# A change to a kernel

A Trainium2 kernel in raw Bass. Each change is traced through the code before it is run; then its result is given, and at the end why.

## The inputs

From the reference program:

~~~python
D_MODEL = 1024
BATCH = 1
SEQ = 256
DEPTH = 1
D_MIX = D_MODEL
D_S5 = D_MIX // 2
S5_GROUP = 16
N_S5_GROUPS = D_S5 // S5_GROUP
S5_STATE = 64
D_GDN = D_MIX - D_S5
GDN_HEAD_DIM = 128
N_GDN_HEADS = D_GDN // GDN_HEAD_DIM
CONV_WIDTH = 4
CHUNK = 64
D_IN = D_S5 + 4 * D_GDN + 2 * N_GDN_HEADS
N_EXPERT_GROUPS = 4
EXPERTS_PER_GROUP = 8
N_EXPERTS = N_EXPERT_GROUPS * EXPERTS_PER_GROUP
TOP_K_IN_GROUP = 2
D_EXPERT = D_MODEL // 4
N_MOD = 6
EPS = 1e-6
DEPTH_2 = 4
N_MIXERS = 3
N_A = (DEPTH_2 + 2) // 3
N_B = (DEPTH_2 + 1) // 3
N_C = DEPTH_2 // 3
D_FF = 2816
NEG_INF = -1e30
HEADS_A = 16
HEAD_DIM_A = D_MODEL // HEADS_A
LEFT_CHUNKS = 8
BAND = (LEFT_CHUNKS + 1) * CHUNK
REL_CLIP = 128
GMLP_CHUNK = 128
D_GATE = D_MODEL
GMLP_GROUPS = 8
GMLP_GROUP_DIM = D_GATE // GMLP_GROUPS
HEADS_C = 8
HEAD_DIM_C = D_MODEL // (2 * HEADS_C)
Q_BLOCK = 128
_drawn_inputs = setup_inputs
def setup_inputs(seed=0):
    out = dict(first_inputs(seed))
    for name, value in second_inputs(seed + 1).items():
        if name != "x":
            out[name + "_2"] = value
    return out
def setup_inputs(seed=0):
    import zlib
    import numpy as np
    out = dict(_drawn_inputs(seed))
    spreads = {}
    factors = {'norm1_g': 3.311,
     'lam_re': 64.0,
     's5_b_re': 4.045,
     's5_b_im': 2.887,
     's5_c_re': 3.217,
     's5_c_im': 3.653,
     'b_glu': 41.285,
     'gdn_norm_g': 3.7,
     'b_ln_g_2': 3.595,
     'b_ln_b_2': 3.162,
     'c_lambda_2': 2.888,
     'norm2_g': 5.974}
    for name, (base, spread) in spreads.items():
        noise = np.random.default_rng([zlib.crc32(name.encode()), seed]).standard_normal(out[name].shape)
        drawn = base * np.exp(spread * noise) if base else spread * noise
        out[name] = jnp.asarray(drawn.astype(out[name].dtype))
    for name, factor in factors.items():
        out[name] = (out[name] * factor).astype(out[name].dtype)
    return out
~~~

## The kernel

This version passes the check below. Parts that the changes do not touch are left out, as marked.

~~~python
import math
from contextlib import ExitStack
import numpy as np
import concourse.bass as bass
from concourse import mybir
F32 = mybir.dt.float32
F32R = mybir.dt.float32r
I32 = mybir.dt.int32
ALU = mybir.AluOpType
ACT = mybir.ActivationFunctionType
AX = mybir.AxisListType.X
P = 128
D = 1024
T = 256
KD = D // P
# ... lines 16 to 26 left out
CS5 = D_S5 // P
# ... lines 28 to 31 left out
S5_TILES = 16
# ... lines 33 to 35 left out
COLS = {}
def _cols(spec):
    at = 0
# ... lines 39 to 42 left out
NCOLS = _cols([("lam_re", 16), ("lam_im", 16), ("log_step", 16), ("s5_d", CS5), ("b_glu", CS5),
               ("conv_w", 12 * CONV), ("norm1", KD), ("norm2", KD), ("gdn_g", 1),
               ("subln", 1), ("c", KD), ("dt_bias", TH), ("a_log", TH), ("lam_c", 4), ("b_ada", 4 * KD), ("ln_g", KD), ("ln_b", KD),
               ("c_re", S5_TILES * 32), ("c_im", S5_TILES * 32)])
MATS = {name: i for i, name in enumerate(["ident", "upto", "ones", "flip"] + [f"level{k}" for k in range(LEVELS)])}
def constants():
# ... lines 49 to 56 left out
    k1 = np.arange(T)
    dist = np.abs(q[:, None] + P - k1).astype(np.float32)
    barred = k1 >= ((q[:, None] + P) // 64 + 1) * 64
    alibi = np.where(barred, np.float32(-1e30), -slopes[:, None, None] * dist)
    alibi = np.repeat(alibi, 2, 0).transpose(1, 0, 2)
    shift = [8 * ((g + 1 + d) % N_GROUPS) for d in range(N_GROUPS) for g in range(N_GROUPS)]
# ... lines 63 to 69 stand in the diff
    def __init__(self):
        self.base = {}
        self.order = {}
        self.at = [0, 0, 0]
    def add(self, name, *counts):
        self.base[name] = tuple(self.at)
        self.at = [a + n for a, n in zip(self.at, counts)]
    def add_order(self, name, slots):
        self.order[name] = tuple(slots)
        self.add(name, *(self.order[name].count(s) for s in range(3)))
# ... lines 80 to 83 left out
PLAN.add_order("w_in", (0, 1) * 5)
PLAN.add("w_glu", 0, 0, 1)
# ... lines 86 to 162 left out
def build(nc, a, out):
    ctx = ExitStack()
    sems = {}
    def S(name):
        if name not in sems:
            sems[name] = ctx.enter_context(nc.semaphore(name))
        return sems[name]
    def sb(name, shape, dt=F32):
        return ctx.enter_context(nc.sbuf_tensor(name, shape, dt))
    with ctx:
# ... lines 173 to 184 left out
        act_f = sb("act_f", [P, KD, T])
# ... lines 186 to 191 left out
        gain_row = sb("gain_row", [P, D])[:]
# ... lines 193 to 201 left out
        small = sb("small", [P, 640])
        half = sb("half", [P, 8])
# ... lines 204 to 206 left out
        arena = sb("arena", [P, 16384])
# ... lines 208 to 218 left out
        psum = ctx.enter_context(nc.psum_tensor("psum", [P, 8, 512], F32))
# ... lines 220 to 223 left out
        def col(name, k=0, n=1):
            at = COLS[name][0] + k
            return cols[:, at:at + n]
# ... lines 227 to 236 left out
        def load(sp, s, n, src):
# ... lines 238 to 240 left out
            sp.dma_start(raw[s][:, :k * src.shape[2]].rearrange("p (k n) -> p k n", k=k), src).then_inc(raw_loaded[s], 16)
# ... lines 242 to 246 left out
        def split_lo(dve, s, n):
            dve.wait_ge(hi_ready[s], n + 1)
            dve.tensor_tensor(wlo[s][:], raw[s][:], whi[s][:].bitcast(F32), ALU.subtract).then_inc(lo_ready[s], 1)
# ... lines 250 to 258 left out
        def slab_free(eng, s):
# ... lines 260 to 266 left out
            else:
                l = int(name[-1])
                eng.wait_ge(S("mix_used"), mix_uses(l, j + n_mix(l) * (name[:2] == "wo")))
                return
            eng.wait_ge(S(("half_used", "pass_gu", "pass_down")[part]), last)
# ... lines 272 to 279 left out
        def slab_lo(dve, name, j):
# ... lines 281 to 285 left out
            dve.tensor_tensor(lo, loaded, hi.bitcast(F32), ALU.subtract).then_inc(S("slab_lo"), 1)
# ... lines 287 to 296 left out
        def proj_t(pe, views, bank, act0=None, act_k=KD, m0=0):
# ... lines 298 to 328 left out
        TILES = tuple(range(NT))
# ... lines 330 to 354 left out
        def power(pool, out_ap, ins, sem):
            ins.then_inc(S("pool_step"), 1)
            pool_steps[0] += 1
            pool.wait_ge(S("pool_step"), pool_steps[0])
            pool.tensor_tensor(out_ap, out_ap, half[:, 0:out_ap.shape[1]], ALU.pow).then_inc(sem, 1)
        def rstd(pool, out_ap, in_ap, scale, eps, sem):
            power(pool, out_ap, pool.tensor_scalar(out_ap, in_ap, scale, eps, ALU.mult, ALU.add), sem)
        def rstd_of_halves(pool, out_ap, means, eps, sem):
            power(pool, out_ap, pool.tensor_scalar(out_ap, means[:, 0:1], means[:, 1:2], eps, ALU.add, ALU.add), sem)
        def pre_pool(pool, n, tiles=TILES):
            for t in tiles:
                pool.wait_ge(S("pre_sums"), 2 * NT * n + 2 * t + 2)
                if n:
                    pool.wait_ge(S("normed"), 2 * NT * (n - 1) + 2 * t + 2)
                rstd_of_halves(pool, r_pre[:, t:t + 1], ss_pre[:, 2 * t:2 * t + 2], EPS, S("pre_rstd"))
        PIECES = ((0, 0, 4, 4), (0, 4, 4, 5), (1, 0, 2, 6), (1, 2, 2, 7), (1, 4, 2, 0), (1, 6, 2, 1))
        N_PIECES = len(PIECES)
        def gain_load(pool, n):
            if n > 2:
                pool.wait_ge(S("normed"), 2 * NT * n)
            pool.dma_start(gain_row, a["gains"][n - 2:n - 1, :].to_broadcast([P, D])).then_inc(S("gain_loaded"), 16)
# ... lines 376 to 414 left out
        def pre_rows_dve(dve, n, tiles=TILES):
            for t in tiles:
                dve.wait_ge(S("pre_rstd"), NT * n + t + 1)
                for h in range(2):
                    hs = slice(h * HALF, (h + 1) * HALF)
                    if n == 0:
                        ins = dve.tensor_scalar(normed_rows(n, t)[:, hs], x[:, t, hs], r_pre[:, t:t + 1], None, ALU.mult)
                    elif n == 1:
                        rows_k = x[:, t, :].rearrange("p (d k) -> p k d", k=KD)[:, 4 * h:4 * h + 4, :]
                        ins = dve.tensor_scalar(th_view(normed_rows(n, t)[:, hs]), rows_k, r_pre[:, t:t + 1], None, ALU.mult)
                    else:
                        dve.wait_ge(S("gain_loaded"), 16 * (n - 1))
                        ins = dve.scalar_tensor_tensor(normed_rows(n, t)[:, hs], x[:, t, hs], r_pre[:, t:t + 1], gain_row[:, hs],
# ... lines 428 to 434 left out
        def pre_mod_act(act, n, n_act, n_f, scales, shifts):
            def modulated(q):
                act.wait_ge(S("transposed"), N_PIECES * n + q + 1)
                t, k0, nk, bank = PIECES[q]
# ... lines 439 to 473 left out
        def steps(eng, name):
            count = [0]
            def done(ins):
                ins.then_inc(S(name), 1)
                count[0] += 1
                eng.wait_ge(S(name), count[0])
            return done
        def bc(ap, n):
            return ap.unsqueeze(2).to_broadcast([P, ap.shape[1], n])
# ... lines 483 to 486 left out
        def y_wait(eng, n, t, h):
            l, part = divmod(n, 3)
            if part == 1 and t:
                eng.wait_ge(S("mix_used"), mix_uses(l, n_mix(l) + 2 * h + 1))
            elif part == 1:
                eng.wait_ge(S("y_ready"), 2 + 2 * n + h + 1)
            elif h:
                eng.wait_ge(S("pass_down"), pass_no(2 * l + part // 2, LAST1 if t else LAST0) + 1)
            else:
                eng.wait_ge(S("y_ready"), 2 + 2 * n + t + 1)
# ... lines 497 to 539 left out
        def ff_up(pe, f, n, half):
            i, t = FF_PASSES[n]
            g = pass_no(f, n)
            if i == 0:
                pe.wait_ge(S("act_lo"), act_before(turn_act_index(ff_norm(f))) + 2 * t + half + 1)
# ... lines 545 to 554 left out
            last.then_inc(S("pass_gu" if half else "half_used"), 1)
# ... lines 556 to 561 left out
        def ff_down(pe, f, n):
# ... lines 563 to 569 left out
            for m in range(2):
                for j in range(2):
                    js, ms = slice(j * P, (j + 1) * P), slice(m * 512, (m + 1) * 512)
# ... lines 573 to 717 left out
        def next_lo(dve, name, j, n):
            if j + 2 < n:
                split_lo(dve, *slab_at(name, j + 2))
# ... lines 721 to 723 left out
        def cols_used(eng, name, j):
            s, n = slab_at(name, j)
            eng.wait_ge(slab_used[s], n + 1)
# ... lines 727 to 809 left out
            post_gain(dve, n, 1, 1)
        at = [64]
        def tiny(n):
            at[0] += n
            return small[:, at[0] - n:at[0]]
# ... lines 815 to 821 stand in the diff
        wsmall = sb("wsmall", [P, KD, 44])
        w_router, w_ab = wsmall[:, :, 0:36], wsmall[:, :, 36:44]
        N_ADA, ADA_FIRST = 6 * D // 256, 2 * D // 256
        mod = arena[:, 0:6 * D]
        ada_tiles = [raw[0][:], raw[1][:], raw[2][:], act_f[:].rearrange("p k t -> p (k t)"), scratch[:, 2048:4096],
                     arena[:, 0:2048], arena[:, 3072:5120]]
# ... lines 828 to 833 left out
        def ada_load(sp, j):
# ... lines 835 to 837 left out
            elif j >= ADA_FIRST + 3:
# ... lines 839 to 855 left out
        def ada_dve(dve, done, j):
            dve.wait_ge(S("ada_used"), j + 1)
            sem = S("proj_evac" if j < ADA_FIRST else "ada_evac")
            part, c = divmod(j, D // 256)
            if part in (2, 5):
                dve.wait_ge(S("bias_loaded"), 32)
                row = mod[:, j * 256:(j + 1) * 256]
                dve.tensor_tensor(row, row, ada_bank(j), ALU.add).then_inc(sem, 1)
            else:
                if part < 2:
                    dve.tensor_tensor(diag[:], ada_bank(j).rearrange("p (k n) -> p k n", k=2), rep(ident, 2), ALU.mult).then_inc(sem, 1)
                else:
                    r = slice(32 * c, 32 * c + 32)
                    picked = diag[r].rearrange("p t n -> p (t n)").rearrange("p (k i) -> p k i", k=KD)
                    dve.tensor_tensor(picked, ada_bank(j)[r].rearrange("p (i k) -> p k i", k=KD),
                                      ident[r, r].unsqueeze(1).to_broadcast([32, KD, 32]), ALU.mult).then_inc(sem, 1)
                dve.wait_ge(sem, j + 1 if j < ADA_FIRST else j - ADA_FIRST + 1)
                if part < 2:
                    done(dve.reduce_sum(modc[:, part, 2 * c:2 * c + 2], diag[:], AX))
                else:
                    done(dve.reduce_sum(modc[r, part - 1, :], picked, AX))
        def mod_dve(dve, done, shift, norm):
            for q in (shift, shift + 1):
# ... lines 879 to 886 stand in the diff
        C1 = 6.28125
        def s5_param_act(act):
            act.wait_ge(S("cols_loaded"), 16)
            act.activation(c_act, col("c", 0, KD), ACT.Silu).then_inc(S("s5_act"), 1)
            act.activation(step_s, col("log_step", 0, 16), ACT.Exp).then_inc(S("s5_act"), 1)
            act.wait_ge(S("s5_dve"), S5_DVE["s5_lr"][0])
            act.activation(rad_s, lr_s, ACT.Exp).then_inc(S("s5_act"), 1)
            act.wait_ge(S("s5_dve"), S5_DVE["s5_angle"][0])
            act.activation(sin_s, red_s, ACT.Sin).then_inc(S("s5_act"), 1)
            act.activation(cos_s, k_s, ACT.Sin).then_inc(S("s5_act"), 1)
        def s5_param_dve(dve, done):
# ... lines 898 to 900 left out
            dve.memset(half[:], -0.5).then_inc(S("s5_dve"), 1)
            dve.wait_ge(S("s5_act"), S5_ACT["s5_step"][0])
            dve.tensor_tensor(lr_s, col("lam_re", 0, 16), step_s, ALU.mult).then_inc(S("s5_dve"), 1)
            done(dve.tensor_tensor(th_s, col("lam_im", 0, 16), step_s, ALU.mult))
            done(dve.tensor_scalar(k_s, th_s, 1 / TWO_PI, 12582912.0, ALU.mult, ALU.add))
            done(dve.tensor_scalar(k_s, k_s, 12582912.0, None, ALU.subtract))
            done(dve.scalar_tensor_tensor(red_s, k_s, -C1, th_s, ALU.mult, ALU.add))
            done(dve.scalar_tensor_tensor(red_s, k_s, -(TWO_PI - C1), red_s, ALU.mult, ALU.add))
            done(dve.tensor_scalar(red_s, red_s, 3.1415925, -3.1415925, ALU.min, ALU.max))
            done(dve.tensor_scalar(k_s, red_s, -1.0, None, ALU.mult))
            done(dve.tensor_tensor(k_s, k_s, red_s, ALU.max))
            dve.tensor_scalar(k_s, k_s, -1.0, math.pi / 2, ALU.mult, ALU.add).then_inc(S("s5_dve"), 1)
# ... lines 913 to 918 stand in the diff
            done(dve.tensor_tensor(den_s, lre, lre, ALU.mult))
            done(dve.tensor_tensor(tmp_s, lim, lim, ALU.mult))
            done(dve.tensor_tensor(den_s, den_s, tmp_s, ALU.add))
            done(dve.reciprocal(den_s, den_s))
            done(dve.tensor_tensor(tmp_s, ca_s, lre, ALU.mult))
            done(dve.tensor_tensor(k_s, cb_s, lim, ALU.mult))
            done(dve.tensor_tensor(k_s, k_s, tmp_s, ALU.add))
            done(dve.tensor_tensor(tmp_s, cb_s, lre, ALU.mult))
# ... lines 927 to 971 stand in the diff
        k_t = area(4, 1024).rearrange("p (c t) -> p c t", c=HEADS)
        v_t = scratch[:, 1024:2048].rearrange("p (c t) -> p c t", c=HEADS)
        qkv = [q_t, k_t, v_t]
        PADT = T + CONV - 1
        pads = [scratch[:, 2048 + s * 2 * PADT:2048 + (s + 1) * 2 * PADT].rearrange("p (m t) -> p m t", m=2) for s in range(2)]
        ab_bank = psum[:, 7, 0:16].rearrange("p (t e) -> p t e", t=NT)
        def w_in_pe(pe):
            cols_pe(pe, "w_in", 0, 10, ADA_FIRST, 0)
            pe.wait_ge(S("narrow_loaded"), 32)
            for t in range(NT):
                for k in range(KD):
                    last = pe.matmul(ab_bank[:, t, :], act_f[:, k, t * P:(t + 1) * P], w_ab[:, k, :], start=k == 0, stop=k == KD - 1)
            last.then_inc(S("gates_raw"), 1)
        def w_in_act(act):
            for j in range(10):
                s = j % 2
                cols_used(act, "w_in", j)
                bank = psum[:, 4 + s, :].rearrange("p (m t) -> p m t", m=2)
                if j < 2:
                    act.activation(u[:, 2 * j:2 * j + 2, :], bank, ACT.Copy).then_inc(S("proj_evac"), 1)
                elif j < 8:
# ... lines 993 to 995 left out
                    act.activation(pads[s][:, :, CONV - 1:], bank, ACT.Copy).then_inc(S("proj_evac"), 1)
                else:
                    act.activation(zs[:, 2 * (j - 8):2 * (j - 8) + 2, :], bank, ACT.Silu).then_inc(S("proj_evac"), 1)
                next_hi(act, "w_in", j, 10)
            split_hi(act, GD, PLAN.base["w_glu"][GD])
        def w_in_dve(dve, done):
            for s in range(2):
# ... lines 1003 to 1008 stand in the diff
                    dst = qkv[jj // 2][:, 2 * (jj % 2):2 * (jj % 2) + 2, :]
                    for i in range(CONV):
                        for m in range(2):
                            w = col("conv_w", (2 * jj + m) * CONV + i)
                            src = pads[j % 2][:, m, i:i + T]
                            if i == 0:
                                last = dve.tensor_scalar(dst[:, m, :], src, w, None, ALU.mult)
                            else:
                                last = dve.scalar_tensor_tensor(dst[:, m, :], src, w, dst[:, m, :], ALU.mult, ALU.add)
# ... lines 1018 to 1053 stand in the diff
                    last = pe.matmul(y, cx_nim[:, j, :], q4[:, m, :], start=False, stop=True)
                last.then_inc(S("s5_y"), 1)
            ada_pe(pe, ADA_FIRST + 8)
            pe.wait_ge(S("glu_lo"), 2)
            pe.wait_ge(lo_ready[GD], PLAN.base["w_glu"][GD] + 1)
            for m in range(2):
                last = proj_t(pe, slab_views(GD, 4), m, act_k=CS5, m0=2 * m)
# ... lines 1061 to 1095 stand in the diff
                dve.tensor_tensor(act_lo[:, 2 * q:2 * q + 2, :], act_f[:, 2 * q:2 * q + 2, :],
                                  act_hi[:, 2 * q:2 * q + 2, :].bitcast(F32), ALU.subtract).then_inc(S("glu_lo"), 1)
            sg = arena[:, 14336:15360].rearrange("p (m t) -> p m t", m=CS5)
            for m in range(CS5):
                dve.wait_ge(S("glu_gate"), m + 1)
                dve.tensor_tensor(act_f[:, m, :], act_f[:, m, :], sg[:, m, :], ALU.mult).then_inc(S("act_f"), 1)
            ada_dve(dve, done, ADA_FIRST + 9)
        def s5_act(act):
            for q in range(2):
                act.wait_ge(S("s5_yd"), 2 * q + 2)
                act.activation(act_f[:, 2 * q:2 * q + 2, :], act_f[:, 2 * q:2 * q + 2, :], ACT.Gelu_apprx_tanh).then_inc(S("glu_f"), 1)
                act.wait_ge(S("glu_f"), q + 1)
                act.activation(act_hi[:, 2 * q:2 * q + 2, :], act_f[:, 2 * q:2 * q + 2, :], ACT.Copy).then_inc(S("glu_hi"), 1)
            sg = arena[:, 14336:15360].rearrange("p (m t) -> p m t", m=CS5)
            act.wait_ge(slab_used[GD], PLAN.base["w_glu"][GD] + 1)
            for m in range(CS5):
                act.activation(sg[:, m, :], psum[:, m // 2, (m % 2) * T:(m % 2 + 1) * T], ACT.Sigmoid, bias=col("b_glu", m))\
                   .then_inc(S("glu_gate"), 1)
        def column_sums(pe, out_ap, sq_ap, sem):
# ... lines 1115 to 1117 left out
            last.then_inc(sem, 1)
        def diagonals(dve, out_ap, cols_ap, sem):
            n = cols_ap.shape[1] // 2
            for i in range(2):
                dve.tensor_tensor(th_view(out_ap[:, i * n * P:(i + 1) * n * P]), rep(ident, n), bc(cols_ap[:, i * n:(i + 1) * n], P),
                                  ALU.mult).then_inc(sem, 1)
        def rows_of(pe, bank, diag_ap, diag_sem, before, sem):
# ... lines 1125 to 1129 left out
            last.then_inc(sem, 1)
# ... lines 1131 to 1152 left out
        def gdn_pe(pe):
            upto = mat("upto")
            pe.wait_ge(S("qk_sq"), 2)
            pe.wait_ge(S("glu_gate"), CS5)
# ... lines 1157 to 1189 left out
            m3, mt3, n3, p3 = (th_view(b) for b in (m_inv, mt_inv, n_t, p_sb))
            for lv in range(LEVELS):
                for hf in range(2):
                    es = range(4 * hf, 4 * hf + 4)
                    if lv:
                        pe.wait_ge(S("inv_done"), 2 * (lv - 1) + hf + 1)
# ... lines 1196 to 1202 left out
                for hf in range(2):
                    es = range(4 * hf, 4 * hf + 4)
                    pe.wait_ge(S("inv_masked"), 2 * lv + hf + 1)
# ... lines 1206 to 1247 left out
        def gdn_act(act):
# ... lines 1249 to 1257 left out
            act.activation(ea_s, col("a_log", 0, TH), ACT.Exp).then_inc(S("gdn_act"), 1)
# ... lines 1259 to 1284 left out
        def gdn_dve(dve, done):
# ... lines 1286 to 1299 left out
            dve.tensor_copy(th_view(g_b), bc(g_s, P)).then_inc(S("g_rows"), 1)
            dve.tensor_copy(th_view(beta_b), bc(beta_s, P)).then_inc(S("g_rows"), 1)
# ... lines 1302 to 1320 left out
            dve.tensor_tensor(tail_s, last_g, gc_s.rearrange("p (h t) -> p h t", h=HEADS)[:, :, 0], ALU.subtract).then_inc(S("tail"), 1)
# ... lines 1322 to 1340 left out
            dve.tensor_tensor(th_view(vb), th_view(banks(2)), bc(beta_s, P), ALU.mult).then_inc(S("nat_read"), 1)
            ada_dve(dve, done, ADA_FIRST + 15)
            halves = [[ap[:, hf * 512:(hf + 1) * 512] for ap in (m_inv, mt_inv, p_sb)] for hf in range(2)]
            for lv in range(LEVELS):
                for hf in range(2):
                    dve.wait_ge(S("inv_p"), 2 * lv + hf + 1)
                    dve.tensor_tensor(th_view(halves[hf][2]), th_view(psum[:, hf, :]), rep(mat(f"level{lv}"), 4), ALU.mult)\
                       .then_inc(S("inv_masked"), 1)
                for hf in range(2):
                    if lv:
                        dve.wait_ge(S("inv_q"), 2 * lv + hf + 1)
                        m, mt = half_blocks(halves[hf][0], lv, 0), half_blocks(halves[hf][1], lv, 1)
                        dve.tensor_tensor(m, m, half_blocks(psum[:, 2 + hf, :], lv, 0), ALU.subtract)
                        dve.tensor_tensor(mt, mt, half_blocks(psum[:, 4 + hf, :], lv, 1), ALU.subtract).then_inc(S("inv_done"), 1)
# ... lines 1355 to 1368 left out
            for h in range(HEADS):
                dve.scalar_tensor_tensor(act_f[:, CS5 + h, :], tok_view(o_f)[:, h, :], col("gdn_g"), zs[:, h, :], ALU.mult, ALU.mult)\
                   .then_inc(S("act_f"), 1)
# ... lines 1372 to 1377 left out
        gmax, gden, wmax, m1, m2, pair_e, w1, w2 = (tiny(NT) for _ in range(8))
# ... lines 1379 to 1405 left out
        def first_places(eng, r):
            for w in ((0,), (1,), (2,), (0, 2), (1,), (0, 1))[r]:
                eng.wait_ge(slab_used[w], PLAN.base["end"][w])
        def router_pe(pe):
            for t in range(NT):
                for k in range(KD):
                    for q, (pt, k0, nk, _) in enumerate(PIECES):
                        if (pt, k0) == (t, k):
                            pe.wait_ge(S("act_f"), 8 * 2 + sum(p[2] for p in PIECES[:q + 1]) // 2)
# ... lines 1415 to 1420 left out
        def gather_pe(pe, q):
            b = BLOCK_ORDER[q]
            pe.wait_ge(S("moe_mask"), q + 1)
            for half in range(2):
                if q >= 2:
                    pe.wait_ge(S("moe_block_f"), 2 * (q - 2) + half + 1)
# ... lines 1427 to 1466 left out
        def down_pe(pe, n):
# ... lines 1468 to 1479 left out
            for m in range(2):
                for j in range(2):
                    js, ms = slice(j * P, (j + 1) * P), slice(m * 512, (m + 1) * 512)
# ... lines 1483 to 1589 left out
        def router_dve(dve, done):
# ... lines 1591 to 1627 left out
            for b in BLOCK_ORDER:
                d, at0 = min(b, 3), P * (b == 4)
# ... lines 1630 to 1707 left out
        SC = T + P
# ... lines 1709 to 1747 left out
        def qkv_act(act, l, j0, j1):
            name = f"mix{l}"
            for j in range(j0, j1):
# ... lines 1751 to 1754 left out
                bank = psum[:, 4 + (j if j < 4 else j % 2), :].rearrange("p (m t) -> p m t", m=2)
                if j < 4:
                    act.activation(v_a[:, :, j * 256:(j + 1) * 256], bank, ACT.Copy).then_inc(S("proj_evac"), 1)
                elif j < 8:
                    act.activation(q_a[:, 2 * j - 8:2 * j - 6, :], bank, ACT.Copy, scale=0.125).then_inc(S("proj_evac"), 1)
                else:
                    act.activation(k_a[:, 2 * j - 16:2 * j - 14, :], bank, ACT.Copy).then_inc(S("proj_evac"), 1)
# ... lines 1762 to 1798 left out
        def att_pe(pe, l):
            n = ATT.index(l)
            turn = mat("ident") if KINDS[l] == 2 else mat("flip")
            def scores(g):
# ... lines 1803 to 1811 left out
                for hh in range(2):
                    h = 2 * g + hh
                    rs, c, bank = slice((h % 2) * 64, (h % 2 + 1) * 64), h // 2, 2 * (g % 2) + hh
# ... lines 1815 to 1829 left out
            def out_of(g):
                pe.wait_ge(S("pt"), TURNS * n + g + 1)
                if g >= 2:
                    if KINDS[l] == 0:
                        pe.wait_ge(S("act_f"), 8 * f_index(l) + g - 1)
                    else:
                        pe.wait_ge(S("att_read"), TURNS * same_before(l) + g - 1)
                for hh in range(2):
                    p0, p1 = pt_a[:, hh * SC:hh * SC + T], pt_a[:, hh * SC + T:(hh + 1) * SC]
                    if KINDS[l] == 0:
                        h = 2 * g + hh
                        dst, vs = psum[hh * 64:(hh + 1) * 64, 6 + g % 2, 0:T], slice(h * 64, (h + 1) * 64)
                    else:
                        dst, vs = psum[:, 6 + g % 2, 0:T], slice(g * P, (g + 1) * P)
# ... lines 1844 to 1866 left out
        def att_act(act, l):
# ... lines 1868 to 1878 left out
            def read_out(g):
                act.wait_ge(S("att_o"), TURNS * n + g + 1)
                o = psum[:, 6 + g % 2, 0:T]
                if KINDS[l] == 0:
                    act.activation(act_f[:, g, :], o, ACT.Copy).then_inc(S("act_f"), 1)
# ... lines 1884 to 1904 left out
        def att_dve(dve, l, done):
# ... lines 1906 to 1913 left out
            def normalise(g):
# ... lines 1915 to 1921 left out
                dve.tensor_tensor(pr[:, :, 0:T], pr[:, :, 0:T], bc(inv[:, 0:2], T), ALU.mult).then_inc(S("prob"), 1)
                dve.tensor_tensor(pr[:, :, T:SC], pr[:, :, T:SC], bc(inv[:, 2:4], P), ALU.mult).then_inc(S("prob"), 1)
# ... lines 1924 to 1931 left out
            if KINDS[l] == 2:
# ... lines 1933 to 1936 left out
                for h in range(8):
                    dve.scalar_tensor_tensor(act_f[:, h, :], act_f[:, h, :], subg, psum[:, h // 2, (h % 2) * T:(h % 2 + 1) * T], ALU.mult, ALU.mult)\
                       .then_inc(S("act_f"), 1)
# ... lines 1940 to 1945 left out
        def gmlp_loads(pool, l):
            pool.wait_ge(S("act_lo"), act_before(act_index(l - 1, 2)) + 4)
            pool.dma_start(ws_in, a["b_w_s"].rearrange("g t s -> t g s")).then_inc(S("ws_in"), 16)
            pool.dma_start(bs_b, a["b_b_s"].to_broadcast([P, D])).then_inc(S("b_rows"), 16)
# ... lines 1950 to 1968 left out
        def gmlp_act(act, l):
            name = f"mix{l}"
            for j in range(8):
                act.wait_ge(S("mix_used"), mix_uses(l, j))
                bank = psum[:, 4 + (j if j < 4 else j % 2), :].rearrange("p (m t) -> p m t", m=2)
# ... lines 1974 to 1977 left out
                else:
                    act.activation(u_b[:, 2 * j - 8:2 * j - 6, :], bank, ACT.Gelu).then_inc(S("proj_evac"), 1)
# ... lines 1980 to 1993 left out
        def gmlp_dve(dve, l, done):
# ... lines 1995 to 2022 left out
            for i in range(4):
# ... lines 2024 to 2027 left out
                dve.tensor_tensor(act_f[:, pair, :], act_f[:, pair, :], u_b[:, pair, :], ALU.mult).then_inc(S("act_f"), 2)
        def row_load(pool, r):
# ... lines 2030 to 2033 left out
            pool.dma_start(rows[:, r % 2, :], a["rows"][r:r + 1, :].to_broadcast([P, D])).then_inc(S(f"row_loaded{r % 2}"), 16)
        @block.sync
        def _(sp):
# ... lines 2037 to 2070 left out
            for s, (name, j) in enumerate(STREAM):
# ... lines 2072 to 2081 left out
                for h, half_src in enumerate(halves):
# ... lines 2083 to 2088 left out
        @block.gpsimd
        def _(pool):
            done = steps(pool, "pool_order")
            pool.dma_start(wsmall[:, :, 0:36], a["w_router"].rearrange("(p k) n -> p k n", p=P)).then_inc(S("narrow_loaded"), 16)
            pool.dma_start(wsmall[:, :, 36:44], a["w_in"][:, 2560:2568].rearrange("(k p) n -> p k n", p=P)).then_inc(S("narrow_loaded"), 16)
# ... lines 2094 to 2099 stand in the diff
            row_load(pool, 0)
            row_load(pool, 1)
            gain_load(pool, 2)
            final_pool(pool)
            pre_pool(pool, 2)
# ... lines 2105 to 2123 left out
        def _(act):
# ... lines 2125 to 2127 left out
            for part in (2, 5):
                gate = slice(part * D, (part + 1) * D)
                act.dma_start(mod[:, gate], a["b_ada"][:, gate].to_broadcast([P, D])).then_inc(S("bias_loaded"), 16)
# ... lines 2131 to 2158 left out
            post_act(act, 3 * LAYERS - 1, 1)
        @block.vector
        def _(dve):
            done = steps(dve, "dve_order")
            dve.wait_ge(S("cols_loaded"), 16)
            s5_param_dve(dve, done)
# ... lines 2165 to 2170 stand in the diff
            pre_dve(dve)
            head_dve(dve, "w_in", 1)
            w_in_dve(dve, done)
            s5_dve(dve, done)
            gdn_dve(dve, done)
            split_dve(dve, 1)
# ... lines 2177 to 2236 left out
def kernel(**inputs):
# ... lines 2238 to 2260 left out
    parts = {
# ... lines 2262 to 2301 left out
~~~

## The check

Each version is built for the chip and then run in the instruction-level simulator with its race detector on. The run must end, and the outputs must be finite and agree with the reference within bounds. A version can fail by a data race, a semaphore race, a deadlock, NaN or inf, wrong values, a read of memory that it has not written, or a refusal by the build. The simulator fills memory that was never written with NaN and refuses most reads of bytes that still belong to an earlier tile.

## Change 1, to the kernel above

~~~diff
--- before.py
+++ after.py
@@ -63,7 +63,10 @@
     first = np.tile(np.concatenate([np.array([8, 7, 6, 5, 4, 3, 2, 1]), 0.1 * np.array([4, 3, 2, 1]), shift]).astype(np.float32), (P, 1))
     return mats, np.ascontiguousarray(alibi.astype(np.float32)), first
 S5_ACT = {"c_act": (1,), "s5_step": (2,), "s5_rad": (3,), "s5_turn": (4, 5)}
-S5_DVE = {"half": (1,), "s5_lr": (2,), "s5_angle": (3,), "s5_coef": (4,)}
+S5_DVE = {"half": (1,), "s5_lr": (2,), "s5_angle": (3,), "turn_pow": (4, 5, 6, 7, 8, 9, 10), "s5_c": (11,), "table_im": (12, 13),
+          "s5_last": (14, 15, 16, 17)}
+TABLE_SHARED = 5
+S5_POOL = {"table": (2, 4, 6, 8, 10, 11, 12), "carry": (13, 14, 15, 16)}
 GDN_ACT = {"gate_exp": (1, 2, 3), "gate_ln": (4,), "eg": (5,), "egc": (6,), "tail_exp": (7,), "decay_exp": (8,), "kc_read": (9,), "vn_read": (10, 12), "state_read": (11,), "gdn_sq": (13,), "gdn_of": (14,)}
 GDN_PE = {"g_cum": (1,), "g_cum_rows": (2,), "beta_rows": (3,), "kk_qk": (4, 5), "k_nat": (6,), "v_nat": (7,), "kc": (8,), "v_new": (9, 11), "state": (10,), "gdn_o": (12,)}
 class Plan:
@@ -815,7 +818,7 @@
         eps_col, one_col, warm = tiny(1), tiny(1), tiny(1)
         c_act = tiny(KD)
         step_s, lr_s, rad_s, th_s, k_s, red_s, sin_s, cos_s, den_s, ca_s, cb_s, tmp_s = (tiny(16) for _ in range(12))
-        turn_w = small[:, at[0]:at[0] + 32]
+        pw = gain_row[:, 0:384]
         g_s, beta_s, sp_s, e_s, gc_s, egc_s, bg_s, ea_s = (tiny(TH) for _ in range(8))
         tail_s = tiny(HEADS)
         f_sum, f_rstd = tiny(NT), tiny(NT)
@@ -879,8 +882,11 @@
                 done(dve.tensor_tensor(modc[:, q, :], modc[:, q, :], col("b_ada", q * KD, KD), ALU.add))
             dve.scalar_tensor_tensor(modc[:, shift + 1, :], modc[:, shift + 1, :], 1.0, col(norm, 0, KD), ALU.add, ALU.mult)\
                .then_inc(S("mod_cols"), 1)
-        e_re = arena[:, 6 * 1024:10 * 1024].rearrange("p (j t) -> p j t", j=S5_TILES)
-        e_im = arena[:, 10 * 1024:14 * 1024].rearrange("p (j t) -> p j t", j=S5_TILES)
+        e_re = arena[:, 6 * 1024:8 * 1024].rearrange("p (j t) -> p j t", j=S5_TILES)
+        e_im = arena[:, 8 * 1024:10 * 1024].rearrange("p (j t) -> p j t", j=S5_TILES)
+        def turn_pow(lv):
+            return (cos_s, sin_s) if lv == 0 else (pw[:, 32 * lv:32 * lv + 16], pw[:, 32 * lv + 16:32 * lv + 32])
+        step_re, step_im, last_re, last_im, carry_re, carry_im, pw_a, pw_b = (pw[:, 256 + 16 * i:272 + 16 * i] for i in range(8))
         cx_re = col("c_re", 0, 512).rearrange("p (j h) -> p j h", j=S5_TILES)
         cx_nim = col("c_im", 0, 512).rearrange("p (j h) -> p j h", j=S5_TILES)
         TWO_PI = 2 * math.pi
@@ -913,6 +919,15 @@
             dve.wait_ge(S("s5_act"), S5_ACT["s5_turn"][1])
             dve.wait_ge(S("s5_act"), S5_ACT["s5_rad"][0])
             lre, lim = col("lam_re", 0, 16), col("lam_im", 0, 16)
+            for lv in range(1, 8):
+                (a_re, a_im), (b_re, b_im) = turn_pow(lv - 1), turn_pow(lv)
+                dve.tensor_tensor(pw_a, a_re, a_re, ALU.mult)
+                dve.tensor_tensor(pw_b, a_im, a_im, ALU.mult)
+                done(dve.scalar_tensor_tensor(b_im, a_re, 2.0, a_im, ALU.mult, ALU.mult))
+                dve.tensor_tensor(b_re, pw_a, pw_b, ALU.subtract).then_inc(S("s5_dve"), 1)
+                dve.wait_ge(S("s5_dve"), S5_DVE["turn_pow"][lv - 1])
+            dve.tensor_tensor(step_re, rad_s, turn_pow(7)[0], ALU.mult)
+            dve.tensor_tensor(step_im, rad_s, turn_pow(7)[1], ALU.mult)
             done(dve.tensor_tensor(ca_s, rad_s, cos_s, ALU.mult))
             done(dve.tensor_scalar(ca_s, ca_s, 1.0, None, ALU.subtract))
             done(dve.tensor_tensor(cb_s, rad_s, sin_s, ALU.mult))
@@ -927,45 +942,52 @@
             done(dve.tensor_tensor(cb_s, ca_s, lim, ALU.mult))
             done(dve.tensor_tensor(cb_s, tmp_s, cb_s, ALU.subtract))
             done(dve.tensor_tensor(cb_s, cb_s, den_s, ALU.mult))
-            dve.tensor_tensor(ca_s, k_s, den_s, ALU.mult).then_inc(S("s5_dve"), 1)
+            done(dve.tensor_tensor(ca_s, k_s, den_s, ALU.mult))
+        def table_part(eng, done, lv, im, at0, sem):
+            d = 1 << lv
+            m1, m2 = (arena[:, at0 + 1024 * i:at0 + 1024 * i + 16 * d].rearrange("p (j t) -> p j t", j=16) for i in range(2))
+            w_re, w_im = turn_pow(lv)
+            src, dst = slice(0, d), slice(d, 2 * d)
+            eng.tensor_tensor(m1, e_re[:, :, src], bc(w_im if im else w_re, d), ALU.mult)
+            done(eng.tensor_tensor(m2, e_im[:, :, src], bc(w_re if im else w_im, d), ALU.mult))
+            eng.tensor_tensor((e_im if im else e_re)[:, :, dst], m1, m2, ALU.add if im else ALU.subtract).then_inc(sem, 1)
         def s5_tables_pool(pool, done):
             pool.wait_ge(S("s5_act"), S5_ACT["s5_turn"][1])
-            wr, wi = turn_w[:, 0:16], turn_w[:, 16:32]
-            w2, w3 = lr_s, th_s
             pool.memset(e_re[:, :, 0:1], 1.0)
-            pool.memset(e_im[:, :, 0:1], 0.0)
-            pool.tensor_copy(wr, cos_s)
-            done(pool.tensor_copy(wi, sin_s))
-            for d in (1, 2, 4, 8, 16, 32, 64, 128):
-                if d == 32:
-                    pre_pool(pool, 0)
-                for at0 in range(0, d, 64):
-                    n = min(d, 64)
-                    m1 = arena[:, 14336:14336 + 16 * n].rearrange("p (j t) -> p j t", j=16)
-                    m2 = arena[:, 15360:15360 + 16 * n].rearrange("p (j t) -> p j t", j=16)
-                    src, dst = slice(at0, at0 + n), slice(d + at0, d + at0 + n)
-                    pool.tensor_tensor(m1, e_re[:, :, src], bc(wr, n), ALU.mult)
-                    done(pool.tensor_tensor(m2, e_im[:, :, src], bc(wi, n), ALU.mult))
-                    done(pool.tensor_tensor(e_re[:, :, dst], m1, m2, ALU.subtract))
-                    pool.tensor_tensor(m1, e_re[:, :, src], bc(wi, n), ALU.mult)
-                    done(pool.tensor_tensor(m2, e_im[:, :, src], bc(wr, n), ALU.mult))
-                    done(pool.tensor_tensor(e_im[:, :, dst], m1, m2, ALU.add))
-                pool.tensor_tensor(w2, wr, wr, ALU.mult)
-                done(pool.tensor_tensor(w3, wi, wi, ALU.mult))
-                done(pool.tensor_tensor(w2, w2, w3, ALU.subtract))
-                done(pool.tensor_tensor(w3, wr, wi, ALU.mult))
-                pool.tensor_tensor(wi, w3, w3, ALU.add)
-                done(pool.tensor_copy(wr, w2))
-            pool.wait_ge(S("s5_dve"), S5_DVE["s5_coef"][0])
-            m1 = arena[:, 14336:14336 + 512].rearrange("p (j t) -> p j t", j=16)
-            m2 = arena[:, 14848:14848 + 512].rearrange("p (j t) -> p j t", j=16)
-            pool.tensor_tensor(m1, cx_re, bc(cb_s, 32), ALU.mult)
-            done(pool.tensor_tensor(m2, cx_nim, bc(cb_s, 32), ALU.mult))
-            done(pool.tensor_tensor(cx_re, cx_re, bc(ca_s, 32), ALU.mult))
-            done(pool.tensor_tensor(cx_re, cx_re, m2, ALU.subtract))
-            done(pool.tensor_tensor(cx_nim, cx_nim, bc(ca_s, 32), ALU.mult))
-            done(pool.tensor_tensor(cx_nim, cx_nim, m1, ALU.add))
-            pool.tensor_scalar(cx_nim, cx_nim, -1.0, None, ALU.mult).then_inc(S("s5_tables"), 1)
+            done(pool.memset(e_im[:, :, 0:1], 0.0))
+            for lv in range(7):
+                if lv:
+                    pool.wait_ge(S("s5_dve"), S5_DVE["turn_pow"][lv - 1])
+                    pool.wait_ge(S("s5_pool"), S5_POOL["table"][lv - 1])
+                    if lv > TABLE_SHARED:
+                        pool.wait_ge(S("s5_dve"), S5_DVE["table_im"][lv - TABLE_SHARED - 1])
+                table_part(pool, done, lv, 0, 14336, S("s5_pool"))
+                if lv < TABLE_SHARED:
+                    pool.wait_ge(S("s5_pool"), 2 * lv + 1)
+                    table_part(pool, done, lv, 1, 14336, S("s5_pool"))
+            pre_pool(pool, 0)
+        def s5_table_dve(dve, done, lv):
+            dve.wait_ge(S("s5_pool"), S5_POOL["table"][lv - 1])
+            table_part(dve, done, lv, 1, 10240, S("s5_dve"))
+            dve.wait_ge(S("s5_dve"), S5_DVE["table_im"][lv - TABLE_SHARED])
+        def s5_c_dve(dve, done):
+            m1, m2 = (arena[:, 12288 + 512 * i:12800 + 512 * i].rearrange("p (j t) -> p j t", j=16) for i in range(2))
+            dve.tensor_tensor(m1, cx_re, bc(cb_s, 32), ALU.mult)
+            done(dve.tensor_tensor(m2, cx_nim, bc(cb_s, 32), ALU.mult))
+            dve.tensor_tensor(cx_re, cx_re, bc(ca_s, 32), ALU.mult)
+            done(dve.tensor_tensor(cx_nim, cx_nim, bc(ca_s, 32), ALU.mult))
+            dve.tensor_tensor(cx_re, cx_re, m2, ALU.subtract)
+            dve.scalar_tensor_tensor(cx_nim, cx_nim, -1.0, m1, ALU.mult, ALU.subtract).then_inc(S("s5_dve"), 1)
+        def s5_carry_pool(pool, done):
+            for gg in range(CS5):
+                js = slice(gg, S5_TILES, 4)
+                pool.wait_ge(S("s5_dve"), S5_DVE["s5_last"][gg])
+                pool.tensor_tensor(carry_re[:, js], last_re[:, js], step_re[:, js], ALU.mult)
+                pool.tensor_tensor(pw_a[:, js], last_im[:, js], step_im[:, js], ALU.mult)
+                pool.tensor_tensor(carry_im[:, js], last_re[:, js], step_im[:, js], ALU.mult)
+                done(pool.tensor_tensor(pw_b[:, js], last_im[:, js], step_re[:, js], ALU.mult))
+                pool.tensor_tensor(carry_re[:, js], carry_re[:, js], pw_a[:, js], ALU.subtract)
+                pool.tensor_tensor(carry_im[:, js], carry_im[:, js], pw_b[:, js], ALU.add).then_inc(S("s5_pool"), 1)
         u = area(0, 1024).rearrange("p (c t) -> p c t", c=CS5)
         zs = area(1, 1024).rearrange("p (c t) -> p c t", c=HEADS)
         q_t = area(3, 1024).rearrange("p (c t) -> p c t", c=HEADS)
@@ -1003,6 +1025,7 @@
                 last = dve.memset(pads[s][:, :, 0:CONV - 1], 0.0)
             last.then_inc(S("pads_zero"), 1)
             for j in range(10):
+                next_lo(dve, "w_in", j, 10)
                 if 2 <= j < 8:
                     jj = j - 2
                     dve.wait_ge(S("proj_evac"), ADA_FIRST + j + 1)
@@ -1018,36 +1041,38 @@
                         if i < CONV - 1:
                             done(last)
                     last.then_inc(S("convolved"), 1)
-                next_lo(dve, "w_in", j, 10)
             split_lo(dve, GD, PLAN.base["w_glu"][GD])
-        parts = [[b[:, i * 512:(i + 1) * 512].rearrange("p (m t) -> p m t", m=2) for i in range(4)]
+        parts = [[b[:, i * 512:(i + 1) * 512].rearrange("p (m t) -> p m t", m=4) for i in range(4)]
                  for b in (arena[:, 14336:16384], scratch[:, 2048:4096])]
+        S5_GROUPS = [(c, gg) for c in range(2) for gg in range(CS5)]
+        def s5_in(g, im):
+            return psum[:, 2 * (g % 2) + im, :].rearrange("p (m t) -> p m t", m=4)
+        def s5_y(m):
+            return psum[:, 4 + m % 2, (m // 2) * T:(m // 2 + 1) * T]
         def s5_pe(pe):
             b_re, b_im = (junk[:, i * 512:(i + 1) * 512].rearrange("p (c s) -> p c s", c=CS5) for i in range(2))
             pe.wait_ge(S("s5_b_loaded"), 16)
             def bu(g):
                 if g >= 2:
                     pe.wait_ge(S("s5_turned"), g - 1)
-                for m in range(2):
-                    j = 2 * g + m
-                    r, c = 32 * (j % 4), j // 4
-                    bank = psum[:, 2 * (g % 2) + m, :]
-                    pe.matmul(bank[:, 0:T], b_re[r:r + 32, c, :], u[r:r + 32, c, :], start=True, stop=True)
-                    last = pe.matmul(bank[:, T:2 * T], b_im[r:r + 32, c, :], u[r:r + 32, c, :], start=True, stop=True)
+                c, gg = S5_GROUPS[g]
+                r = slice(32 * gg, 32 * gg + 32)
+                for i, b in enumerate((b_re, b_im)):
+                    for m in range(4):
+                        last = pe.matmul(s5_in(g, i)[:, m, :], b[r, m, :], u[r, m, c * P:(c + 1) * P], start=True, stop=True)
                 last.then_inc(S("s5_bu"), 1)
             pe.wait_ge(S("proj_evac"), ADA_FIRST + 10)
-            pe.wait_ge(S("s5_tables"), 1)
             bu(0)
-            for g in range(8):
+            pe.wait_ge(S("s5_dve"), S5_DVE["s5_c"][0])
+            for g, (c, gg) in enumerate(S5_GROUPS):
                 if g < 7:
                     bu(g + 1)
                 ada_pe(pe, ADA_FIRST + g)
                 pe.wait_ge(S("s5_states"), g + 1)
                 q1, q4, q2, q3 = parts[g % 2]
-                for m in range(2):
-                    j = 2 * g + m
-                    r, c = 32 * (j % 4), j // 4
-                    y = psum[r:r + 32, 4 + c % 2, (c // 2) * T:(c // 2 + 1) * T]
+                for m in range(4):
+                    j, r = 4 * m + gg, slice(32 * gg, 32 * gg + 32)
+                    y = s5_y(m)[r, c * P:(c + 1) * P]
                     pe.matmul(y, cx_re[:, j, :], q1[:, m, :], start=True, stop=False)
                     pe.matmul(y, cx_re[:, j, :], q2[:, m, :], start=False, stop=False)
                     pe.matmul(y, cx_nim[:, j, :], q3[:, m, :], start=False, stop=False)
@@ -1061,35 +1086,45 @@
             last.then_inc(slab_used[GD], 1)
             ada_pe(pe, ADA_FIRST + 9)
         def s5_dve(dve, done):
-            for g in range(8):
+            dve.wait_ge(S("s5_pool"), S5_POOL["table"][6])
+            for g, (c, gg) in enumerate(S5_GROUPS):
                 p1, p2, p3, p4 = parts[g % 2]
                 dve.wait_ge(S("s5_bu"), g + 1)
                 if g >= 2:
                     dve.wait_ge(S("s5_y"), g - 1)
-                b = psum[:, 2 * (g % 2):2 * (g % 2) + 2, :]
-                er, ei = e_re[:, 2 * g:2 * g + 2, :], e_im[:, 2 * g:2 * g + 2, :]
-                dve.tensor_tensor(p1, b[:, :, 0:T], er, ALU.mult)
-                dve.tensor_tensor(p2, b[:, :, T:2 * T], ei, ALU.mult)
-                dve.tensor_tensor(p3, b[:, :, T:2 * T], er, ALU.mult)
-                ins = dve.tensor_tensor(p4, b[:, :, 0:T], ei, ALU.mult)
+                bu_re, bu_im = s5_in(g, 0), s5_in(g, 1)
+                js = slice(gg, S5_TILES, 4)
+                er, ei = e_re[:, js, :], e_im[:, js, :]
+                dve.tensor_tensor(p1, bu_re, er, ALU.mult)
+                dve.tensor_tensor(p2, bu_im, ei, ALU.mult)
+                dve.tensor_tensor(p3, bu_im, er, ALU.mult)
+                ins = dve.tensor_tensor(p4, bu_re, ei, ALU.mult)
                 ins.then_inc(S("s5_turned"), 1)
                 dve.wait_ge(S("s5_turned"), g + 1)
                 dve.tensor_tensor(p1, p1, p2, ALU.add)
                 done(dve.tensor_tensor(p3, p3, p4, ALU.subtract))
-                for m in range(2):
-                    r = rad_s[:, 2 * g + m:2 * g + m + 1].to_broadcast([P, T])
+                if c:
+                    dve.wait_ge(S("s5_pool"), S5_POOL["carry"][gg])
+                    dve.tensor_tensor(p1[:, :, 0], p1[:, :, 0], carry_re[:, js], ALU.add)
+                    done(dve.tensor_tensor(p3[:, :, 0], p3[:, :, 0], carry_im[:, js], ALU.add))
+                for m in range(4):
+                    r = rad_s[:, 4 * m + gg:4 * m + gg + 1].to_broadcast([P, P])
                     dve.tensor_tensor_scan(p2[:, m, :], r, p1[:, m, :], 0.0, ALU.mult, ALU.add)
                     last = dve.tensor_tensor_scan(p4[:, m, :], r, p3[:, m, :], 0.0, ALU.mult, ALU.add)
                 done(last)
+                if c == 0:
+                    dve.tensor_copy(last_re[:, js], p2[:, :, P - 1])
+                    dve.tensor_copy(last_im[:, js], p4[:, :, P - 1]).then_inc(S("s5_dve"), 1)
                 dve.tensor_tensor(p1, p2, er, ALU.mult)
                 dve.scalar_tensor_tensor(p3, p4, -1.0, ei, ALU.mult, ALU.mult)
+                if c == 0:
+                    dve.wait_ge(S("s5_dve"), S5_DVE["s5_last"][gg])
                 dve.tensor_tensor(p4, p4, er, ALU.mult)
                 dve.tensor_tensor(p2, p2, ei, ALU.mult).then_inc(S("s5_states"), 1)
                 ada_dve(dve, done, ADA_FIRST + g)
             dve.wait_ge(S("s5_y"), 8)
-            for c in range(CS5):
-                y = psum[:, 4 + c % 2, (c // 2) * T:(c // 2 + 1) * T]
-                dve.scalar_tensor_tensor(act_f[:, c, :], u[:, c, :], col("s5_d", c), y, ALU.mult, ALU.add).then_inc(S("s5_yd"), 1)
+            for m in range(CS5):
+                dve.scalar_tensor_tensor(act_f[:, m, :], u[:, m, :], col("s5_d", m), s5_y(m), ALU.mult, ALU.add).then_inc(S("s5_yd"), 1)
             ada_dve(dve, done, ADA_FIRST + 8)
             for q in range(2):
                 dve.wait_ge(S("glu_hi"), q + 1)
@@ -2094,6 +2129,7 @@
             pool.dma_start(first[:], a["first"]).then_inc(S("first_loaded"), 16)
             pool.wait_ge(S("s5_dve"), S5_DVE["half"][0])
             s5_tables_pool(pool, done)
+            s5_carry_pool(pool, done)
             pre_pool(pool, 1)
             pool.wait_ge(S("x_ready"), NT)
             pool.dma_start(slot_no, a["slot_no"]).then_inc(S("slot_no_loaded"), 16)
@@ -2165,6 +2201,10 @@
             dve.wait_ge(S("mats_loaded"), 16)
             for j in range(ADA_FIRST):
                 ada_dve(dve, done, j)
+                if j == 0:
+                    s5_c_dve(dve, done)
+                elif j in (2, 4):
+                    s5_table_dve(dve, done, TABLE_SHARED + j // 2 - 1)
             pre_rows_dve(dve, 0)
             mod_dve(dve, done, 0, "norm1")
             head_dve(dve, "w_in", 0)
~~~

### Trace

1. Hunks in order.
- Count tables: new `s5_dve` counts 4–17; new semaphore `s5_pool` 1–16.
- `turn_w` is replaced by `pw = gain_row[:, 0:384]`.
- `e_re`/`e_im` shrink to [128,16,128] at arena 6144:8192 and 8192:10240; `turn_pow`, `step_*`, `last_*`, `carry_*`, `pw_a/b` live in `pw`.
- DVE squares the turn seven times and forms `step_*`.
- Tables are split between Pool (scratch 14336) and DVE (10240); C scaling moves to DVE (12288:13312); Pool computes carries; `s5_tables` is gone.
- `next_lo` moves to the top of the `w_in_dve` loop.
- `s5_pe`/`s5_dve` regroup into 2 chunks × 4 row groups, banks 0–3 in, 4–5 out.
- Call sites on Pool and DVE.

2. `s5_dve` increments, in DVE program order: half 1, lr 2, angle 3, `b_re` for lv 1..7 gives 4..10, and the `ca_s` increment is now a `done`. Then j=0 `s5_c_dve` gives 11, j=2 (lv 5+1−1=5) gives 12, j=4 (lv 6) gives 13, and g=0..3 give 14..17. This matches the table, and only DVE increments it. `s5_pool`: lv 0..4 give 1..10, lv 5 gives 11, lv 6 gives 12, carries give 13..16. Only Pool increments it. Each wait value has one meaning.

3. `pw` layout. lv=1 takes 32:64, lv=7 takes 224:256, and the eight names take 256:384, so nothing overlaps. In the squaring loop `pw_a`, `pw_b` precede `done(b_im)`. The Trainium skill (PSUM — Partial Sum Buffer) gives the VectorE queue as strict FIFO but warns that an increment on a trailing nop is not a completion signal, while an engine-attached one fires on completion. Here the increment is on `b_im` and the wait stands before the subtract. `dve.wait_ge(s5_dve, turn_pow[lv-1])` covers both the next level's read of `b_re` and its overwrite of `pw_a`. `step_*` are read only by Pool after count 14.

4. Can `gain_load(pool, 2)` overwrite `pw` too early? It has no wait for n=2, but on Pool it follows `s5_carry_pool`, `pre_pool(pool, 1)` (`pre_sums` ≥ 2·NT+2) and `pool.wait_ge(S("x_ready"), NT)`. The incrementers of those two semaphores are left out. The printed n=1 norm reads `x` and feeds the router, downstream of the mixer that contains `s5_dve`'s last `carry` read. The printed lines show no early overwrite.

5. Pool tables. lv0 (d=1): `cos_s`/`sin_s` follow the `s5_act` ≥ 5 wait and column 0 follows `done(memset)`. The re part gives 1, `wait 2*0+1` frees m1/m2, and the im part gives 2. lv3 waits `s5_dve` ≥ 6 (power 3) and `s5_pool` ≥ 6, reads 0:8, writes 8:16. lv5 waits 8 and 10, writes `e_re[32:64]`. lv6 waits 9, 11 and `table_im[0]`=12, because it reads `e_im[0:64]`. Scratch at d=64 is 14336:15360 and 15360:16384, ending at the arena's end. All operands are SBUF and elementwise on the same partitions, so the cross-core warning in the Trainium skill (GPSIMD Engine Reference) is not touched.

6. DVE tables. lv5 waits `table[4]`=10, reads columns 0:32, writes `e_im[32:64]`, while Pool writes `e_re[32:64]`: disjoint elements. lv6 waits 11 for `e_re[32:64]`; its own wait on 12 covers `e_im` and the scratch. Scratch is 10240:12288 and C scratch is 12288:13312. Both lie in the old `e_im` range, clear of `mod` (0:6144). All 128 columns of both tables get written.

7. Is there a cycle? Pool lv6 needs DVE count 12, which needs Pool 10 and `ada_used` ≥ 3; neither depends on lv6. DVE j=4 needs 11, which needs only 8 and 10. `pre_pool(0)` follows lv6 and feeds `pre_rows_dve(0)`, which DVE reaches after j=4. Carry gg waits 14+gg, produced at g=gg, and DVE needs 13+gg only at g=4+gg. No cycle forms.

8. `s5_c_dve`. m1=c_re·cb and m2=c_im·cb complete before the in-place scalings (`done`), and a second `done` precedes the final pair. The results are c_re·ca − c_im·cb and −c_im·ca − c_re·cb, equal to the removed Pool block. `ca_s`, `cb_s` were closed by `done`.

9. Waits lost with `s5_tables`. Three of the things that it ordered through PE matter here. C before the output matmuls is now `pe.wait_ge(s5_dve, 11)`. Tables before DVE's reads are now `s5_pool` ≥ 12 plus DVE's own wait on 13. Pool scratch before `parts[0]` is written is the same wait on 12. `bu(0)` reads only `junk` and `u`, covered by `s5_b_loaded` and `proj_evac`.

10. `next_lo` moved. At j=0 it waits `hi_ready` for slab 2, which ACT issues via `next_hi` after `cols_used(0)`, so the `wlo` overwrite still follows PE's use of slab 0. At j=4, ACT's evacuation into `pads[0]` needs the convolution of j=2 (its wait is left out), which DVE finished two trips earlier. PE's slab 4 got its low half at j=2. j=8 and 9 do nothing.

11. PSUM inputs. g=0: banks 0,1, rows 0:32. g=1: banks 2,3, rows 32:64. g=2: banks 0,1, rows 64:96 after `s5_turned` ≥ 1. g=7: banks 2,3, rows 96:128. All matmuls into one bank within a group share a row tile, and a different row tile enters that bank only after a semaphore, which meets the skill's row-tile warning. Each matmul is a closed `start`/`stop` group of 128 columns. DVE reads one PSUM operand per instruction.

12. PSUM outputs. `s5_y(m)[r, c*128:]` for g=5, m=2 is bank 4, partitions 32:64, columns 384:512. Each four-matmul group closes before the next `start=True`, which clears bits and not data. DVE reads after `s5_y` ≥ 8. j=4m+gg gives j%4=gg and j//4=m, the old row and channel mapping, and `js`, `rad_s[4m+gg]` agree.

13. Carry arithmetic. With z_t=e^{−iθt}x_t and the scan z_t=r·z_{t−1}+e^{−iθt}bu_t, the second chunk's first input gains r·e^{iθ}·x_127=r·e^{iθ128}·z_127. `turn_pow(7)` is e^{iθ·128} and `step=rad·that`. carry_re=lr·sr−li·si and carry_im=lr·si+li·sr are the complex product. Shapes are [128,4] on both sides of the add.

14. Neighbours in `s5_dve`. The carry adds follow `done(p3)` and the wait on 13+gg, and end in `done` before the scans. The `last` copies follow `done(last)`. For `c == 0` the overwrites of `p4`, `p2` wait on 14+gg. On Pool, `done` precedes the final subtract and add. Successive gg use columns gg, gg+4, …, so unwaited overlap between trips, and between DVE's `last_*` writes and Pool's reads, touches disjoint elements.

15. Forecast. No fault follows from the printed lines: counts, ranges and arithmetic agree. The riskiest new accesses are Pool's read of `e_im[32:64]`, closed by the `table_im[0]` wait, and DVE's write of `parts[0]` over Pool's scratch, closed by `dve.wait_ge(S("s5_pool"), S5_POOL["table"][6])`. Residual doubt is the `gain_row` alias, which rests on `x_ready`. The version should pass.

Verdict before the run: it passes the check (chance of passing: 80 in 100).

### Result

The version passed the check. It also gave the right result on a Trainium2 chip.

## Why change 1 passed

A near version failed with a data race:

~~~text
PsumBankConflict: PSUM bank conflict (core 0): DVE READ(psum) and the earlier PE WRITE(psum) both use PSUM bank 0, partitions 0-31, and nothing orders them: the earlier instruction is PE instruction #586 and engine DVE is only synchronized with PE instructions through #584.
Prior Instruction I-9714 :  PE Matmult out=[dt.float32@psum_set+384:[[4096, 128], [1, 128]]] in=[dt.float32@arena_set+256:[[16384, 32], [1, 128]], dt.float32@scratch_set+640:[[4096, 32], [1, 128]]] start_tensor_calc=True stop_tensor_calc=True tile_size=(32, 128) tile_position=(0, 0) 
[cut]
~~~

From that version to this one (the hunks that bear on the fault; 6 others are left out):

~~~diff
--- before.py
+++ after.py
@@ -1047,8 +1047,7 @@
         S5_GROUPS = [(c, gg) for c in range(2) for gg in range(CS5)]
         def s5_in(g, im):
-            at = (g % 2) * T + im * P
-            return psum[:, 0:4, at:at + P]
-        def s5_y(gg):
-            return psum[:, 4 + gg % 2, (gg // 2) * T:(gg // 2 + 1) * T]
+            return psum[:, 2 * (g % 2) + im, :].rearrange("p (m t) -> p m t", m=4)
+        def s5_y(m):
+            return psum[:, 4 + m % 2, (m // 2) * T:(m // 2 + 1) * T]
         def s5_pe(pe):
             b_re, b_im = (junk[:, i * 512:(i + 1) * 512].rearrange("p (c s) -> p c s", c=CS5) for i in range(2))
@@ -1058,8 +1057,8 @@
                     pe.wait_ge(S("s5_turned"), g - 1)
                 c, gg = S5_GROUPS[g]
-                for m in range(4):
-                    r = slice(32 * m, 32 * m + 32)
-                    for i, b in enumerate((b_re, b_im)):
-                        last = pe.matmul(s5_in(g, i)[:, m, :], b[r, gg, :], u[r, gg, c * P:(c + 1) * P], start=True, stop=True)
+                r = slice(32 * gg, 32 * gg + 32)
+                for i, b in enumerate((b_re, b_im)):
+                    for m in range(4):
+                        last = pe.matmul(s5_in(g, i)[:, m, :], b[r, m, :], u[r, m, c * P:(c + 1) * P], start=True, stop=True)
                 last.then_inc(S("s5_bu"), 1)
             pe.wait_ge(S("proj_evac"), ADA_FIRST + 10)
~~~

The exposed place is the overlap of PE and DVE on the S5 input banks. `s5_pe` issues `bu(g + 1)` while DVE still reads group g. The only wait inside `bu` is `s5_turned` ≥ g − 1 for g ≥ 2, so `bu(1)` has none.

The deciding rule is in the Trainium skill (PSUM — Partial Sum Buffer): two engines on one bank × quadrant collide even at disjoint columns. The message agrees.

The near version's `s5_in` returned `psum[:, 0:4, at:at + P]` with `at = (g % 2) * T + im * P`, so consecutive groups shared banks 0–3 and differed only in columns. For g=1, im=1, at = 384, and m=0 is bank 0: the message's `psum_set+384`, tile (0, 0). PE #584 is likely the last matmul of `bu(0)`, and #586 the second of `bu(1)`. The DVE read is likely group 0's, after `s5_bu` ≥ 1.

Here `psum[:, 2 * (g % 2) + im, :]` gives even groups banks 0–1 and odd groups banks 2–3, as `2 * (g % 2) + m` did in the original kernel. Reuse two groups later follows `s5_turned`. With four m in one bank and no wait between them, `r = slice(32 * gg, 32 * gg + 32)` keeps them on one row tile, which meets the same page's row-tile warning.

The trace in hindsight. Step 11 decided it: banks 0,1 for g=0, banks 2,3 for g=1, reuse after `s5_turned` ≥ 1, one row tile per bank. It left unstated that `bu(1)` runs unwaited beside DVE's reads of group 0, and step 15 ranked other accesses as riskiest instead of this one. Step 4 rested on the left-out incrementers of `pre_sums` and `x_ready`; step 10 on the left-out `next_hi` and the left-out wait before the `pads` write. The version's pass, with the run ending and no race reported, settles both doubts for the check, the `gain_row` alias included.

To carry over. When a change re-lays a double-buffered PSUM input that PE fills one group ahead of DVE's read, compute the bank of groups g and g+1 and confirm they differ; separate columns of one bank × quadrant do not separate two engines.
